# A change to a kernel

A Trainium2 kernel in raw Bass. Each change is traced through the code before it is run; then its result is given, and at the end why.

## The inputs

From the reference program:

~~~python
D_MODEL = 1024
BATCH = 1
SEQ = 512
DEPTH = 2
CHUNK = 64
RMS_EPS = 1e-6
S5_WIDTH = 512
S5_GROUP_CH = 16
S5_GROUPS = S5_WIDTH // S5_GROUP_CH
S5_STATE = 64
ML_HEADS = 4
ML_HEAD_DIM = 128
ML_WIDTH = ML_HEADS * ML_HEAD_DIM
ML_CONV = 4
AB_IN = S5_WIDTH + 3 * ML_WIDTH
AB_OUT = S5_WIDTH + ML_WIDTH
SWA_Q_HEADS = 16
SWA_KV_HEADS = 2
SWA_GROUP = SWA_Q_HEADS // SWA_KV_HEADS
SWA_HEAD_DIM = 64
SWA_WINDOW = 128
SWA_WIN_CHUNKS = SWA_WINDOW // CHUNK
SWA_QKV = (SWA_Q_HEADS + 2 * SWA_KV_HEADS) * SWA_HEAD_DIM
N_REL_BUCKETS = 32
REL_MAX_DIST = 128
D_FF = 2816
FFN_CONV = 3
N_EVEN = (DEPTH + 1) // 2
N_ODD = DEPTH // 2
kernel_name = 'hybrid_s5_mlstm_swa_convffn'
~~~

The reference program's inputs, by name, type and shape:

~~~text
x: float32 [1, 512, 1024]
rel_bias: float32 [32, 16]
norm_mix_g: float32 [2, 1024]
norm_ffn_g: float32 [2, 1024]
norm_final_g: float32 [1024]
ffn_w_up: float32 [2, 1024, 5632]
ffn_conv_w: float32 [2, 3, 2816]
ffn_conv_b: float32 [2, 2816]
ffn_w_down: float32 [2, 2816, 1024]
ab_w_in: float32 [1, 1024, 2048]
s5_log_dt: float32 [1, 32]
s5_a_re: float32 [1, 32, 64]
s5_a_im: float32 [1, 32, 64]
s5_b_re: float32 [1, 32, 64, 16]
s5_b_im: float32 [1, 32, 64, 16]
s5_c_re: float32 [1, 32, 16, 64]
s5_c_im: float32 [1, 32, 16, 64]
s5_d: float32 [1, 512]
s5_w_glu: float32 [1, 512, 512]
ml_conv_w: float32 [1, 4, 512]
ml_conv_b: float32 [1, 512]
ml_w_q: float32 [1, 4, 128, 128]
ml_w_k: float32 [1, 4, 128, 128]
ml_w_gates: float32 [1, 1536, 8]
ml_b_gates: float32 [1, 8]
ml_norm_g: float32 [1, 512]
ab_w_out: float32 [1, 1024, 1024]
swa_w_qkv: float32 [1, 1024, 1280]
swa_b_qkv: float32 [1, 1280]
swa_sinks: float32 [1, 16]
swa_w_o: float32 [1, 1024, 1024]
~~~

## The kernel

This version passes the check below. Parts that the changes do not touch are left out, as marked.

~~~python
from contextlib import ExitStack
import numpy as np
import concourse.bass as bass
from concourse import mybir
P = 128
SEQ = 512
DM = 1024
KB = DM // P
D_FF = 2816
FJ = D_FF // P
HEADS = 4
SB = SEQ // P
GROUPS, GCH, STATE = 32, 16, 64
PAIRS = GROUPS // 2
CH = P // GCH
NCH = SEQ // CH
SUP = 8
QH, AHD, WIN = 16, 64, 64
NC = SEQ // WIN
KW = 2 * WIN + 1
EPS = 1e-6
DEN_SCALE = EPS * P / DM
NUM_BANK = (6, 0, 6, 6)
Y_AFTER = ((), (), (0, 1), (2, 3))
EXPM_LOG = 10
T_IN, T_QK = 0, 16
T_YB = 17
T_GLU = 19
T_YA = 21
T_OUT = 23
T_UP = [27, 113]
T_DN = [T_UP[0] + 2 * FJ, T_UP[1] + 2 * FJ]
T_QKV = T_DN[0] + 3 * KB
NQKV = 10
T_WO = T_QKV + NQKV
T_END = T_DN[1] + 3 * KB
assert T_WO + KB == T_UP[1] and T_END % 2 == 1
O_IN, O_QK, O_GLU, O_OUT = 0, 16, 24, 28
O_UP = [36, 106]
O_DN = [O_UP[0] + 2 * FJ, O_UP[1] + 2 * FJ]
O_QKV = O_DN[0] + KB
O_WO = O_QKV + NQKV
assert O_WO + KB == O_UP[1]
RAWS, RING = 2, 4
IN_BANKS = 7
COLS = {}
def _col(name, n):
    COLS[name] = (sum(w for _, w in COLS.values()), n)
for _n, _w in (("g_mix0", KB), ("g_ffn0", KB), ("g_mix1", KB), ("g_ffn1", KB), ("g_fin", KB),
               ("fw0", 4 * FJ), ("fw1", 4 * FJ), ("mlw", 4 * HEADS), ("mlb", HEADS), ("mlg", HEADS),
               ("bqkv", NQKV), ("sink", QH // 2), ("bgate", 1), ("ddiag", GROUPS),
               ("ldt", PAIRS), ("are", PAIRS), ("aim", PAIRS), ("wg", 12 * 8)):
    _col(_n, _w)
NCOL = sum(w for _, w in COLS.values())
OUT_TILES = [T_YA, T_YA, T_YA + 1, T_YA + 1] + [T_OUT + k for k in range(4)]
OUT_SPLITS = [None, T_YA + RING, None, T_YA + 1 + RING] + [T_OUT + k + RING for k in range(4)]
WO_TILES = [T_WO + m for m in range(KB)]
WO_SPLITS = [T_WO + m + RING for m in range(KB)]
def used_count(t):
    return t + 1 if t < T_QK else t if t < T_GLU else t - 2
class Steps:
    def __init__(self, sem):
        self.sem, self.n, self.i, self.per = sem, 0, None, 0
    def up(self, ins):
        ins.then_inc(self.sem, 1)
        self.n += 1
    def value(self):
        return self.n if self.i is None else self.i * self.per + self.n
    def enter(self, i, per):
        self.i, self.per, self.base = i, per, self.n
    def leave(self, iters):
        assert self.n - self.base == self.per, (self.n - self.base, self.per)
        self.i, self.n = None, self.base + self.per * iters
def build(nc, wstream, xT, params, bc, consts, band, outT, u_scratch, y_scratch):
    f32, f32r = mybir.dt.float32, mybir.dt.float32r
    ACT, ALU, AX = mybir.ActivationFunctionType, mybir.AluOpType, mybir.AxisListType
    ctx = ExitStack()
    def sem(name):
        return ctx.enter_context(nc.semaphore(name))
    top = [nc.sbuf_base + (-nc.sbuf_base) % 64]
    def at(name, shape, offset, dt=f32):
        return nc.alloc_sbuf_tensor_at(name, shape, dt, offset=offset)
    def size(shape):
        return (int(np.prod(shape[1:])) * 4 + 63) // 64 * 64
    def sb(name, shape, dt=f32):
        o = top[0]
        top[0] += size(shape)
        return at(name, shape, o, dt)
# ... lines 89 to 91 left out
    xn_at = top[0]
# ... lines 93 to 95 left out
    ident, tri = con[:, 0, :], con[:, 1, :]
# ... lines 97 to 103 left out
    prm = sb("prm", [P, NCOL + 1])
    def col(name, j=0, parts=P):
        o = COLS[name][0] + j
        return prm[0:parts, o:o + 1]
    def cols(name, parts=P):
        o, n = COLS[name]
        return prm[0:parts, o:o + n]
    base = top[0]
    end = nc.sbuf_usable_end
    def plan(*items, start=base):
        o, out = start, []
        for name, shape, dt in items:
            out.append(at(name, shape, o, dt))
            o += size(shape)
        assert o <= end, (items[0][0], o - end)
        return out
# ... lines 120 to 126 left out
    (fre, fim, gre, gim, m1re, m1im, uc, uperm, xchi, xclo, sigo, xs, ksb) = plan(
        ("fre", F2, f32), ("fim", F2, f32), ("gre", F2, f32), ("gim", F2, f32),
        ("m1re", F2, f32), ("m1im", F2, f32), ("uc", [P, GROUPS, NCH], f32), ("uperm", [P, 4, SEQ], f32),
        ("xchi", [P, 4, SEQ], f32r), ("xclo", [P, 4, SEQ], f32r), ("sigo", [P, 4, SEQ], f32),
        ("xs", [P, 2, PAIRS, NCH + 1], f32), ("ksb", [P, GCH, GROUPS], f32))
# ... lines 132 to 134 left out
    qT = at("qT", [P, HEADS, SEQ], base + 4 * size(F2))
    kT = at("kT", [P, HEADS, SEQ], base + 5 * size(F2))
    vT = at("vT", [P, HEADS, SEQ], base + 6 * size(F2) + 8192)
# ... lines 138 to 144 left out
    bcp, xpad, cacc, xcf, ptmp, sm = plan(
        ("bcp", [P, 4, PAIRS * GCH], f32), ("xpad", [P, 3 + SEQ], f32), ("cacc", [P, SEQ], f32),
        ("xcf", [P, SEQ], f32), ("ptmp", [P, 4, 256], f32), ("sm", [P, 40, PAIRS], f32), start=tail)
    s5x_at = tail + 4096 + 2112 + 4096 + 4096 + 2560
    q_re, q_im = plan(("q_re", [P, SUP, PAIRS], f32), ("q_im", [P, SUP, PAIRS], f32),
                      start=s5x_at)
    keep_at = s5x_at + 1024
    acol, = plan(("acol", [P, SB, HEADS], f32), start=keep_at)
    qk2, aj2 = plan(("qk2", [P, 2 * PAIRS, SUP], f32), ("aj2", [P, 2 * PAIRS, SUP], f32), start=ssum_at)
    st1 = at("st1", [P, 2 * PAIRS, SUP], xn_at)
    st2 = at("st2", [P, 2 * PAIRS, SUP], xn_at + 1024)
    cdiag = at("cdiag", [P, 2, PAIRS, 2, GCH], xn_at + 4 * 2048)
    XD = [P, 2, PAIRS // 2, 2, NCH]
    xdiag = [at("xdiag0", XD, base + 6 * size(F2) + 8192), at("xdiag1", XD, xn_at + 8 * 2048)]
    hsq = at("hsq", [P, SEQ], xn_at + 2048)
    dsq = at("dsq", [P, 2, SEQ], xn_at + 2 * 2048)
    g8 = at("g8", [8, SEQ], xn_at + 6 * 2048)
    lf = at("lf", [HEADS, SEQ], xn_at + 7 * 2048)
    fcum = at("fcum", [HEADS, SEQ], xn_at + 14 * 2048)
    arow = at("arow", [HEADS, SEQ], xn_at + 15 * 2048)
    nmrow = at("nmrow", [HEADS, 2, SEQ], ssum_at - 4096)
    (aq, akd, avT, vwin, bandsb, sbuf2, pbuf, ptb, obuf, st) = plan(
        ("aq", [P, 8, SEQ], f32), ("akd", [P, 2, WIN + SEQ], f32), ("avT", [P, WIN + SEQ], f32),
        ("vwin", [P, NC, P], f32), ("bandsb", [P, 8, P], f32), ("sbuf2", [P, 2, 4, KW], f32),
        ("pbuf", [P, 4, 4, KW], f32), ("ptb", [P, 2, SEQ], f32), ("obuf", [P, 8, SEQ], f32),
        ("st", [P, 4, 3, 4], f32))
    assert base + 16384 + 2 * 2304 + 2304 + 2 * 4096 + 8 * 4096 + 16384 <= h_at
    outb = at("outb", [P, KB, SEQ], base)
    bank = [ctx.enter_context(nc.psum_tensor(f"bank{b}", [P, SEQ], f32)) for b in range(8)]
# ... lines 174 to 194 left out
    k_ready, k_copied, k_final, toep_clear, toep_built = (sem(n) for n in (
        "k_ready", "k_copied", "k_final", "toep_clear", "toep_built"))
    m1_ready, m1_copied = sem("m1_ready"), sem("m1_copied")
    s5in_ready, s5in_copied, scan_done = sem("s5in_ready"), sem("s5in_copied"), sem("scan_done")
    qk_ready, gates_ready, gates_copied, fsel_ready = (sem(n) for n in (
        "qk_ready", "gates_ready", "gates_copied", "fsel_ready"))
# ... lines 201 to 203 left out
        "acol_ready", "acol_copied", "vtok_ready", "vtok_copied"))
    nmb_ready, emb_ready, e_done, sc_ready, w_done, w_used = (sem(n) for n in (
        "nmb_ready", "emb_ready", "e_done", "sc_ready", "w_done", "w_used"))
    hsq_done, dsq_done, num_gated, floor_done, hms_ready, hms_added, hfac_done, yb_done = (sem(n) for n in (
        "hsq_done", "dsq_done", "num_gated", "floor_done", "hms_ready", "hms_added", "hfac_done", "yb_done"))
    y_ready, y_copied, y_saved, y_back, gelu_done = (sem(n) for n in (
        "y_ready", "y_copied", "y_saved", "y_back", "gelu_done"))
    gahi_done, galo_done, glu_ready, glusig_done, ya_done = (sem(n) for n in (
        "gahi_done", "galo_done", "glu_ready", "glusig_done", "ya_done"))
    x_back, cdiag_set, xdiag_zero, xdiag_set = (sem(n) for n in (
        "x_back", "cdiag_set", "xdiag_zero", "xdiag_set"))
    kdup_in = sem("kdup_in")
    qkv_done, vwin_ready, vwin_copied = sem("qkv_done"), sem("vwin_ready"), sem("vwin_copied")
    asc_ready, asc_read, asc_done, aexp_done, anorm_done, apt_ready, apt_copied, ao_ready, ao_copied = (sem(n) for n in (
        "asc_ready", "asc_read", "asc_done", "aexp_done", "anorm_done", "apt_ready", "apt_copied", "ao_ready", "ao_copied"))
    asum_inv = sem("asum_inv")
    out_done, out_saved = sem("out_done"), sem("out_saved")
    block = ctx.enter_context(nc.Block())
    def wait_tile_used(eng, t):
        if isinstance(t, tuple):
            eng.wait_ge(tile_used, t[1] * t[2] + used_count(t[0]))
        elif t == T_QK:
            eng.wait_ge(qk_ready, 8)
        elif t in (T_GLU, T_GLU + 1):
            eng.wait_ge(glu_ready, 2 * (t - T_GLU + 1))
        else:
            eng.wait_ge(tile_used, used_count(t))
    @block.sync
    def _(sp):
# ... lines 233 to 239 left out
        def load(t, s, need):
            sp.wait_ge(lo_done, need)
            sp.dma_start(raw[:, s, :], wstream[t]).then_inc(raw_in[s], 16)
        def loads(t0, t1):
            with sp.Fori(t0 // 2, t1 // 2) as r:
                need0, need1 = sp.snap(r * 2 - 1), sp.snap(r * 2)
                sp.wait_ge(lo_done, need0)
                sp.dma_start(raw[:, 0, :], pairs_of[r, 0]).then_inc(raw_in[0], 16)
                sp.wait_ge(lo_done, need1)
                sp.dma_start(raw[:, 1, :], pairs_of[r, 1]).then_inc(raw_in[1], 16)
# ... lines 250 to 255 left out
        for s in range(CH):
            src = u_scratch.rearrange("m (g i) s c -> i (m g) s c", i=GCH)[:, :, CH - 1 - s, :]
            sp.dma_start(uc[s * GCH:(s + 1) * GCH, :, :], src).then_inc(u_back, 16)
        loads(10, T_QK)
        load(T_QK, 0, T_QK - 1)
# ... lines 261 to 264 left out
        for t in range(CH):
            sp.dma_start(toep[(CH - 1 - t) * GCH:P, t, :, :],
                         ksb[0:(t + 1) * GCH, :, :]).then_inc(toep_built, 16)
        load(T_YA + 1, 0, T_YA)
        for half in range(2):
            sp.wait_ge(y_copied, 2 * half + 2)
            for s in range(CH):
                sp.dma_start(y_scratch.rearrange("g i s c -> s i g c")[s, :, 16 * half:16 * half + 16, :],
                             ysb[s * GCH:(s + 1) * GCH, 16 * half:16 * half + 16, :]).then_inc(y_saved, 16)
            sp.wait_ge(y_saved, 16 * CH * (half + 1))
            for m in (2 * half, 2 * half + 1):
                sp.dma_start(uperm[:, m, :], y_scratch.rearrange("(m g) i s c -> m (g i) (s c)", g=8)[m]
# ... lines 277 to 295 left out
    def _(pool):
        steps = Steps(pool_step)
        G = nc.gpsimd
        def do(ins):
            steps.up(ins)
        def settle():
            pool.wait_ge(pool_step, steps.value())
        G.memset(ones[:, :], 1.0)
        G.memset(prm[:, NCOL:NCOL + 1], EPS)
# ... lines 305 to 307 left out
        def sum_squares(first):
            for m in range(KB):
                add_square(KB * first + m, m)
        def add_square(n, m):
            pool.wait_ge(sq_done, n + 1)
            if m == 0:
                pool.wait_ge(mean_done, n // KB)
                G.tensor_copy(ssum[:, :], sq[:, m % 2, :]).then_inc(acc_done, 1)
            else:
                pool.wait_ge(acc_done, n)
                G.tensor_tensor(ssum[:, :], ssum[:, :], sq[:, m % 2, :], ALU.add).then_inc(acc_done, 1)
        pool.wait_ge(params_in, 16)
        S = [sm[:, j, :] for j in range(40)]
        lr, zr, zi, wr, wi, pr, pi, mr, mi, den, cr, ci = S[:12]
        T = S[12:16]
        li = cols("aim")
        def tt(o, a, b, op):
            do(G.tensor_tensor(o, a, b, op))
        def ts(o, a, s1, op0, s2=None, op1=ALU.bypass):
            if s2 is None:
                do(G.tensor_scalar(o, a, s1, None, op0))
            else:
                do(G.tensor_scalar(o, a, s1, s2, op0, op1))
        def cmul(orr, oi, ar, ai, br, bi, t):
            tt(t[0], ar, br, ALU.mult)
            tt(t[1], ai, bi, ALU.mult)
            tt(t[2], ar, bi, ALU.mult)
            tt(t[3], ai, br, ALU.mult)
            settle()
            tt(orr, t[0], t[1], ALU.subtract)
            tt(oi, t[2], t[3], ALU.add)
            settle()
# ... lines 340 to 368 left out
        settle()
        G.tensor_tensor(den, T[0], T[1], ALU.add).then_inc(lam_sq, 1)
        pool.wait_ge(lam_sq, 1)
        cmul(cr, ci, mr, mi, lr, wi, T)
# ... lines 373 to 378 left out
        def bro(ap, n):
            return ap.unsqueeze(1).to_broadcast([P, n, PAIRS])
# ... lines 381 to 385 left out
        B = [bcp[:, j, :].rearrange("p (a b) -> p a b", b=GCH) for j in range(4)]
        def wide(ap):
            return ap.unsqueeze(2).to_broadcast([P, PAIRS, GCH])
        def step_view(tensor, s):
            return tensor[:, :, s * GCH:(s + 1) * GCH]
# ... lines 391 to 396 left out
        settle()
        G.tensor_tensor(B[3], B[3], T3[0], ALU.subtract).then_inc(g_built, 1)
        pool.wait_ge(g_built, 1)
        pool.wait_ge(mean_done, 1)
# ... lines 401 to 410 left out
        ts(r2[:, 1, :, :], r2[:, 0, :, :], 1.0, ALU.mult)
        G.tensor_scalar(i2[:, 0, :, :], i2[:, 1, :, :], -1.0, None, ALU.mult).then_inc(prep_done, 1)
        pool.wait_ge(prep_done, 1)
        settle()
        pool.wait_ge(s5in_copied, 2)
        X = [xs[:, r, :, 1:NCH + 1].rearrange("p j (s i) -> p j s i", i=SUP) for r in range(2)]
        XX = xs[:, :, :, 1:NCH + 1].rearrange("p r j (s i) -> p (r j) s i", i=SUP)
        def axpy(dst, co, prev, a, b, shape):
            tt(a, co[0].to_broadcast(shape), prev[0], ALU.mult)
            half = [shape[0], PAIRS] + list(shape[2:])
            tt(b[:, 0:PAIRS], co[1][:, 0:PAIRS].to_broadcast(half), prev[1][1], ALU.mult)
            tt(b[:, PAIRS:], co[1][:, PAIRS:].to_broadcast(half), prev[1][0], ALU.mult)
            settle()
            tt(a, a, b, ALU.add)
            settle()
            tt(dst, dst, a, ALU.add)
            settle()
# ... lines 428 to 457 left out
    def _(act):
        steps = Steps(act_step)
        A = nc.scalar.activation
        def split_hi(t, i=0, per=0):
            act.wait_ge(raw_in[t % RAWS], i * (8 * per) + 16 * (t // RAWS + 1))
            if t >= RING:
                wait_tile_used(act, (t - RING, i, per) if per else t - RING)
            A(whi[:, t % RING, :], raw[:, t % RAWS, :], ACT.Copy).then_inc(hi_done, 1)
        def square(src, n, slot, i=0, per=0):
            if n >= 2:
                act.wait_ge(acc_done, i * per + n - 1)
            A(sq[:, slot, :], src, ACT.Square).then_inc(sq_done, 1)
        def root_mean_square(n):
            A(warm[:, :], prm[:, NCOL:NCOL + 1], ACT.Sqrt)
            act.wait_ge(mean_done, n + 1)
            if n:
                act.wait_ge(out_freed, (0, O_IN + 16, O_DN[0], O_WO, O_DN[1])[n])
            A(rstd[:, :], bank[7][:, :], ACT.Sqrt, bias=prm[:, NCOL:NCOL + 1]).then_inc(rms_done, 1)
        def operand_hi(src, g):
            for m in range(KB):
                A(xhi[:, m, :], src[:, m, :], ACT.Copy, scale=col(g, m)).then_inc(xhi_done, 1)
# ... lines 479 to 531 left out
        def decay(hd, s):
            act.wait_ge(nmb_ready, hd + 1)
            if hd:
                act.wait_ge(w_done, SB * (hd - 1) + s + 1)
            A(ebuf[:, s, P * s:], bank[2][:, P * s:], ACT.Exp, bias=acol[:, s, hd:hd + 1]).then_inc(e_done, 1)
        def head_squares(hd):
            act.wait_ge(w_used, SB * (hd + 1))
            if hd:
                act.wait_ge(hms_ready, hd)
            A(hsq[:, :], bank[NUM_BANK[hd]][:, :], ACT.Square).then_inc(hsq_done, 1)
            if hd >= 2:
                act.wait_ge(yb_done, hd - 1)
            A(dsq[:, hd % 2, :], bank[NUM_BANK[hd] + 1][:, :], ACT.Square, scale=DEN_SCALE ** 0.5).then_inc(dsq_done, 1)
        def head_factor(hd):
            act.wait_ge(hms_added, hd + 1)
            steps.up(A(dsq[:, hd % 2, :], dsq[:, hd % 2, :], ACT.Ln, scale=float(DM // P)))
            act.wait_ge(act_step, steps.value())
            A(dsq[:, hd % 2, :], dsq[:, hd % 2, :], ACT.Exp, scale=-0.5).then_inc(hfac_done, 1)
        def head_hi(hd):
            act.wait_ge(o_scaled, hd + 1)
            A(xhi[:, 4 + hd, :], hb[:, hd % 2, :], ACT.Copy).then_inc(ybhi_done, 1)
        def s5_output(q):
            act.wait_ge(y_ready, q + 1)
            A(ysb[:, 8 * q:8 * q + 8, :],
              bank[q % 2][:, :].rearrange("p (g c) -> p g c", c=NCH), ACT.Copy).then_inc(y_copied, 1)
        def s5_states():
            act.wait_ge(scan_done, 1)
            act.wait_ge(xdiag_zero, 1)
            for half in range(2):
                for r in range(2):
                    A(xdiag[half][0:STATE, r, :, 0, :], xs[0:STATE, r, 8 * half:8 * half + 8, 0:NCH],
                      ACT.Copy).then_inc(xdiag_set, 1)
# ... lines 564 to 584 left out
        for half in range(2):
            act.wait_ge(y_back, 16 * 2 * (half + 1))
            for m in (2 * half, 2 * half + 1):
                A(uperm[:, m, :], uperm[:, m, :], ACT.Gelu_apprx_tanh).then_inc(gelu_done, 1)
# ... lines 589 to 591 left out
        for half in range(2):
            split_hi(T_YA + half)
        def gate(m):
            act.wait_ge(glu_ready, m + 1)
            A(gsig[:, m, :], bank[4 + m][:, :], ACT.Sigmoid).then_inc(glusig_done, 1)
        def gated_hi(m):
            act.wait_ge(out_freed, O_GLU + m + 1)
            A(xhi[:, m, :], yaf[:, m, :], ACT.Copy).then_inc(yahi_done, 1)
# ... lines 600 to 608 left out
        def residual_squares(splits, o0, n, g):
            for m in range(KB):
                if m < KB - 1 and splits[m]:
                    split_hi(splits[m])
                act.wait_ge(out_freed, o0 + m + 1)
                if m == KB - 1:
                    operand_hi(h, g)
                square(h[:, m, :], KB * n + m, m % 2)
            split_hi(splits[-1])
# ... lines 618 to 629 left out
            def down(i, last):
                for s in range(12):
                    if not (last and s >= 8):
                        split_hi(d0 + s + RING, i, 12)
                    if s % 3 == 2:
                        m = s // 3
                        act.wait_ge(out_freed, i * 4 + (O_DN[l] + m + 1))
                        square(h[:, i * 4 + s // 3, :], KB * n + s // 3, (s // 3) % 2, i, 4)
                        if l == 0:
                            o = COLS["g_mix1"][0] + m
                            A(xhi[:, i * 4 + m, :], h[:, i * 4 + m, :], ACT.Copy,
                              scale=prm[:, bass.ds(i * 4 + o, 1)]).then_inc(xhi_done, 1)
# ... lines 642 to 691 left out
    def _(dve):
        steps = Steps(dve_step)
        V = nc.vector
        def settle():
            dve.wait_ge(dve_step, steps.value())
        def split_lo(t, i=0, per=0):
            dve.wait_ge(hi_done, i * per + (t + 1))
            V.tensor_tensor(wlo[:, t % RING, :], raw[:, t % RAWS, :], whi[:, t % RING, :].bitcast(f32),
                            ALU.subtract).then_inc(lo_done, 1)
        def operand_lo(src, g, k):
            for m in range(KB):
                dve.wait_ge(xhi_done, KB * k + m + 1)
                V.scalar_tensor_tensor(out=xlo[:, m, :], in0=src[:, m, :], scalar=col(g, m),
                                       in1=xhi[:, m, :].bitcast(f32), op0=ALU.mult,
                                       op1=ALU.subtract).then_inc(xlo_done, 1)
        def row_factor(n):
            dve.wait_ge(rms_done, n + 1)
            V.reciprocal(rstd[:, :], rstd[:, :]).then_inc(rstd_done, 1)
            dve.wait_ge(rstd_done, n + 1)
        dve.wait_ge(params_in, 16)
        for t in range(RING):
            dve.wait_ge(x_in[t], 16)
            for m in (2 * t, 2 * t + 1):
                dve.wait_ge(xhi_done, m + 1)
                V.scalar_tensor_tensor(out=xlo[:, m, :], in0=xin[:, m, :], scalar=col("g_mix0", m),
                                       in1=xhi[:, m, :].bitcast(f32), op0=ALU.mult,
                                       op1=ALU.subtract).then_inc(xlo_done, 1)
            split_lo(t)
        for m in range(KB):
            dve.wait_ge(sq_done, m + 1)
            if m:
                dve.wait_ge(acc_done, m)
                V.tensor_tensor(ssum[:, :], ssum[:, :], sq[:, m % 2, :], ALU.add).then_inc(acc_done, 1)
            else:
                V.tensor_copy(ssum[:, :], sq[:, 0, :]).then_inc(acc_done, 1)
# ... lines 727 to 731 left out
        for t in range(16):
# ... lines 733 to 743 left out
            elif t < 8:
# ... lines 745 to 759 left out
                V.tensor_tensor(xclo[:, m, :], xcf[:, :], xchi[:, m, :].bitcast(f32),
                                ALU.subtract).then_inc(xclo_done, 1)
            elif t < 12:
                if m == 0:
                    dve.wait_ge(u_saved, 16)
                V.tensor_tensor(vT[:, m, :], src[:, :], rstd[:, :], ALU.mult).then_inc(out_freed, 1)
            else:
                V.tensor_tensor(sigo[:, m, :], src[:, :], rstd[:, :], ALU.mult).then_inc(out_freed, 1)
# ... lines 768 to 779 left out
        def read_out(s):
            pw, pv = (q[:, s, :].unsqueeze(2).to_broadcast([P, PAIRS, GCH]) for q in (q_re, q_im))
            for o, a, b in zip(T4, (c_re, c_im, c_im, c_re), (pw, pv, pw, pv)):
                steps.up(V.tensor_tensor(o, a, b, ALU.mult))
            settle()
            steps.up(V.tensor_tensor(fre[:, :, s * GCH:(s + 1) * GCH], T4[0], T4[1], ALU.add))
            steps.up(V.tensor_tensor(fim[:, :, s * GCH:(s + 1) * GCH], T4[2], T4[3], ALU.subtract))
            settle()
        for s in range(3):
            read_out(s)
        for b in range(8):
            dve.wait_ge(qk_ready, b + 1)
            V.tensor_copy((qT if b < 4 else kT)[:, b % 4, :], bank[b % 4][:, :]).then_inc(out_freed, 1)
        split_lo(T_QK + RING)
        for s in range(3, CH):
            read_out(s)
        dve.wait_ge(gates_ready, 1)
        V.tensor_scalar(g8[:, :], bank[4][0:8, :], col("bgate", 0, 8), None, ALU.add).then_inc(gates_copied, 1)
        dve.wait_ge(lnf_done, 1)
        steps.up(V.scalar_tensor_tensor(out=lf[:, :], in0=bank[5][0:HEADS, :], scalar=0.0, in1=lf[:, :],
                                        op0=ALU.min, op1=ALU.subtract))
        settle()
        steps.up(V.tensor_tensor_scan(fcum[:, :], ones[0:HEADS, 0:1].to_broadcast([HEADS, SEQ]), lf[:, :], 0.0,
                                      ALU.mult, ALU.add))
        settle()
        steps.up(V.tensor_tensor(arow[:, :], g8[0:HEADS, :], fcum[:, :], ALU.subtract))
        settle()
        steps.up(V.tensor_tensor_scan(lf[:, :], arow[:, :], arow[:, :], 0.0, ALU.max, ALU.max))
        settle()
        V.tensor_tensor(nmrow[:, 1, :], lf[:, :], fcum[:, :], ALU.add).then_inc(sum_rows, 1)
        V.tensor_scalar(nmrow[:, 0, :], lf[:, :], -1.0, None, ALU.mult).then_inc(rows_done, 1)
        dve.wait_ge(acol_ready, 1)
        V.tensor_copy(acol[:, :, :], bank[4][:, 0:SB * HEADS].rearrange("p (s h) -> p s h", h=HEADS)
                      ).then_inc(acol_copied, 1)
        dve.wait_ge(k_ready, 1)
        V.tensor_copy(ksb[:, :, :], bank[6][:, :].rearrange("p (g i) -> p i g", i=GCH)).then_inc(k_copied, 1)
        skip = cacc[0:GCH, :].rearrange("p (i g) -> p i g", i=GCH)
        steps.up(V.tensor_tensor(skip, ident[0:GCH, 0:GCH].unsqueeze(2).to_broadcast([GCH, GCH, GROUPS]),
                                 cols("ddiag", GCH).unsqueeze(1).to_broadcast([GCH, GCH, GROUPS]), ALU.mult))
        dve.wait_ge(k_copied, 1)
        settle()
        V.tensor_tensor(ksb[0:GCH, :, :], ksb[0:GCH, :, :], skip, ALU.add).then_inc(k_final, 1)
        def weights(k):
            hd, s = k // SB, k % SB
            dve.wait_ge(e_done, k + 1)
            diag = ebuf[:, s, P * s:P * (s + 1)]
            steps.up(V.scalar_tensor_tensor(out=diag, in0=diag, scalar=1.0, in1=tri, op0=ALU.min, op1=ALU.mult))
            settle()
            dve.wait_ge(sc_ready, k + 1)
            if k >= 2:
                dve.wait_ge(w_used, k - 1)
            V.scalar_tensor_tensor(out=wbuf[:, k % 2, 0:SEQ - P * s], in0=bank[4 + k % 2][:, 0:SEQ - P * s],
                                   scalar=float(P) ** -0.5, in1=ebuf[:, s, P * s:],
                                   op0=ALU.mult, op1=ALU.mult).then_inc(w_done, 1)
        def head_gate(hd):
            dve.wait_ge(hsq_done, hd + 1)
            V.tensor_tensor(hb[:, hd % 2, :], bank[NUM_BANK[hd]][:, :], sigo[:, hd, :], ALU.mult).then_inc(num_gated, 1)
            dve.wait_ge(emb_ready, hd + 1)
            dve.wait_ge(dsq_done, hd + 1)
            V.scalar_tensor_tensor(out=dsq[:, hd % 2, :], in0=bank[3][:, :], scalar=DEN_SCALE,
                                   in1=dsq[:, hd % 2, :], op0=ALU.mult, op1=ALU.max).then_inc(floor_done, 1)
        def head_sum(hd):
            dve.wait_ge(hms_ready, hd + 1)
            dve.wait_ge(floor_done, hd + 1)
            V.tensor_tensor(dsq[:, hd % 2, :], dsq[:, hd % 2, :], bank[3][:, :], ALU.add).then_inc(hms_added, 1)
        def head_scale(hd):
            dve.wait_ge(num_gated, hd + 1)
            dve.wait_ge(hfac_done, hd + 1)
            V.tensor_tensor(hb[:, hd % 2, :], hb[:, hd % 2, :], dsq[:, hd % 2, :], ALU.mult).then_inc(o_scaled, 1)
        def head_lo(hd):
            dve.wait_ge(ybhi_done, hd + 1)
            V.tensor_tensor(xlo[:, 4 + hd, :], hb[:, hd % 2, :], xhi[:, 4 + hd, :].bitcast(f32),
                            ALU.subtract).then_inc(yb_done, 1)
        for m in range(HEADS):
            dve.wait_ge(sigo_done, m + 1)
# ... lines 855 to 857 left out
        for hd in range(HEADS):
# ... lines 859 to 867 left out
            if hd == 2:
                dve.wait_ge(scan_done, 1)
                dve.wait_ge(xdiag_zero, 1)
                for half in range(2):
                    for r in range(2):
                        V.tensor_copy(xdiag[half][STATE:P, r, :, 1, :],
                                      xs[STATE:P, r, 8 * half:8 * half + 8, 0:NCH]).then_inc(xdiag_set, 1)
            if hd + 1 < HEADS:
                weights(SB * (hd + 1))
# ... lines 877 to 882 left out
        for m in range(4):
            dve.wait_ge(gahi_done, m + 1)
            V.tensor_tensor(xlo[:, m, :], uperm[:, m, :], xhi[:, m, :].bitcast(f32),
                            ALU.subtract).then_inc(galo_done, 1)
        for half in range(2):
            wait_tile_used(dve, T_YB + half)
            split_lo(T_YA + half)
        def gated_lo(m):
            dve.wait_ge(yahi_done, m + 1)
            V.tensor_tensor(xlo[:, m, :], yaf[:, m, :], xhi[:, m, :].bitcast(f32),
                            ALU.subtract).then_inc(ya_done, 1)
        def gated(m):
            dve.wait_ge(glusig_done, m + 1)
            V.tensor_tensor(yaf[:, m, :].rearrange("p (c s) -> p c s", s=CH),
                            uperm[:, m, :].rearrange("p (s c) -> p c s", s=CH),
                            gsig[:, m, :].rearrange("p (s c) -> p c s", s=CH), ALU.mult).then_inc(out_freed, 1)
# ... lines 899 to 907 left out
        def residual(tiles, splits, o0, g, n):
            for m in range(KB):
                wait_tile_used(dve, tiles[m])
                if m < KB - 1 and splits[m]:
                    split_lo(splits[m])
                V.tensor_tensor(h[:, m, :], h[:, m, :], bank[(o0 + m) % 4][:, :], ALU.add).then_inc(out_freed, 1)
            dve.wait_ge(out_freed, o0 + KB)
            operand_lo(h, g, n)
            split_lo(splits[-1])
            row_factor(n)
        def mlp(l):
            t0, d0, fw = T_UP[l], T_DN[l], "fw%d" % l
            V.memset(gpad[:, 0:2], 0.0)
            with dve.Fori(0, FJ // 2) as i:
                steps.enter(i, 4)
                for jj in range(2):
                    j = FJ * l + jj
                    def tap(k):
                        o = COLS[fw][0] + FJ * k + jj
                        return prm[:, bass.ds(i * 2 + o, 1)]
# ... lines 928 to 939 left out
                    V.scalar_tensor_tensor(out=cbuf[:, :], in0=gpad[:, 0:SEQ], scalar=tap(0),
                                           in1=cbuf[:, :], op0=ALU.mult, op1=ALU.add).then_inc(conv_done, 1)
                    wait_tile_used(dve, (t0 + 2 * jj + 1, i, 4))
                    split_lo(t0 + 2 * jj + 1 + RING, i, 4)
# ... lines 944 to 949 left out
                    V.tensor_tensor(alo[:, i * 2 + jj, :], abuf[:, :], ahi[:, i * 2 + jj, :].bitcast(f32),
                                    ALU.subtract).then_inc(alo_done, 1)
            steps.leave(FJ // 2)
            def down(i, last):
                for s in range(12):
# ... lines 955 to 957 left out
                    if s % 3 == 2:
                        m = s // 3
                        V.tensor_tensor(h[:, i * 4 + m, :], h[:, i * 4 + m, :], bank[(O_DN[l] + m) % 4][:, :],
                                        ALU.add).then_inc(out_freed, 1)
                        if l == 0:
                            o = COLS["g_mix1"][0] + m
                            dve.wait_ge(out_freed, i * 4 + (O_DN[0] + m + 1))
                            dve.wait_ge(xhi_done, i * 4 + (2 * KB + m + 1))
                            V.scalar_tensor_tensor(
                                out=xlo[:, i * 4 + m, :], in0=h[:, i * 4 + m, :],
                                scalar=prm[:, bass.ds(i * 4 + o, 1)], in1=xhi[:, i * 4 + m, :].bitcast(f32),
                                op0=ALU.mult, op1=ALU.subtract).then_inc(xlo_done, 1)
            if l == 0:
                with dve.Fori(0, 2) as i:
# ... lines 972 to 982 left out
        for m in range(NQKV):
# ... lines 984 to 1000 left out
            dst = avT[:, WIN:] if m == 1 else aq[:, m - 2, :]
            V.tensor_tensor(dst, src[:, :], rstd[:, :], ALU.mult).then_inc(out_freed, 1)
            dve.wait_ge(out_freed, O_QKV + m + 1)
            V.tensor_scalar(dst, dst, col("bqkv", m), None, ALU.add).then_inc(qkv_done, 1)
        dve.wait_ge(band_in, 16)
        for kv in range(2):
            steps.up(V.tensor_copy(sbuf2[:, kv, :, KW - 1], cols("sink")[:, 4 * kv:4 * kv + 4]))
        def scores(w):
# ... lines 1009 to 1014 left out
            V.scalar_tensor_tensor(
                out=s4, in0=bank[4 + w % 2][:, :].rearrange("p (j k) -> p j k", k=P), scalar=float(AHD) ** -0.5,
                in1=bandsb[:, 4 * kv:4 * kv + 4, :], op0=ALU.mult, op1=ALU.add).then_inc(asc_read, 1)
            dve.wait_ge(asc_read, w + 1)
            if c == 0:
# ... lines 1020 to 1024 left out
            settle()
            V.tensor_scalar(nmx, nmx, -1.0, None, ALU.mult).then_inc(asc_done, 1)
        def invert(w):
            dve.wait_ge(aexp_done, w + 1)
            V.reciprocal(st[:, w % 4, 2, :], st[:, w % 4, 1, :]).then_inc(asum_inv, 1)
# ... lines 1030 to 1034 left out
        for m in range(KB):
            dve.wait_ge(oahi_done, m + 1)
            V.tensor_tensor(xlo[:, m, :], obuf[:, m, :], xhi[:, m, :].bitcast(f32),
                            ALU.subtract).then_inc(oalo_done, 1)
        residual(WO_TILES, WO_SPLITS, O_WO, "g_ffn1", 3)
        mlp(1)
# ... lines 1041 to 1045 left out
    def _(pe):
        MM = nc.tensor.matmul
        def block3(dst, slot, b, rhi, rlo, start, stop):
            wh, wl = whi[:, slot, b * P:(b + 1) * P], wlo[:, slot, b * P:(b + 1) * P]
            MM(dst, wh, rhi, start=start, stop=False)
            MM(dst, wh, rlo, start=False, stop=False)
            return MM(dst, wl, rhi, start=False, stop=stop)
        def product(t, o, i=0, per=0, fresh=None):
            pe.wait_ge(lo_done, i * per + (t + 1))
            if o >= 4:
                pe.wait_ge(out_freed, i * per + (o - 3))
            for b in range(KB):
                if fresh is not None:
                    pe.wait_ge(fresh[0], fresh[1] + b + 1)
                ins = block3(bank[o % 4][:, :], t % RING, b, xhi[:, b, :], xlo[:, b, :], b == 0, b == KB - 1)
            ins.then_inc(tile_used, 1)
        def mean(n):
            pe.wait_ge(acc_done, KB * (n + 1))
            MM(bank[7][:, :], mean_w[:, :], ssum[:, :], start=True, stop=True).then_inc(mean_done, 1)
        def transpose(dst, src, k):
            return nc.tensor.transpose(dst, src, ident[0:k, 0:k])
        pe.wait_ge(consts_set, 1)
# ... lines 1068 to 1089 left out
        pe.wait_ge(g_built, 1)
        for b in range(8):
            if b >= 2:
                pe.wait_ge(m1_copied, b - 1)
            for k in range(4):
                ins = transpose(bank[5 + b % 2][:, k * P:(k + 1) * P],
                                (gre if b < 4 else gim)[:, 4 * (b % 4) + k, :], P)
            ins.then_inc(m1_ready, 1)
        pe.wait_ge(m1_copied, 8)
        pe.wait_ge(u_back, 16 * CH)
        pe.wait_ge(rstd_done, 1)
        for r, m1 in enumerate((m1re, m1im)):
            for g in list(range(0, GROUPS, 2)) + list(range(1, GROUPS, 2)):
                p0, j = STATE * (g % 2), g // 2
                ins = MM(bank[4 + 2 * r + j // 8][p0:p0 + STATE, (j % 8) * NCH:(j % 8 + 1) * NCH],
                         m1[:, j, p0:p0 + STATE], uc[:, g, :], start=True, stop=True)
            ins.then_inc(s5in_ready, 1)
        pe.wait_ge(lo_done, T_QK + 1)
        pe.wait_ge(xclo_done, HEADS)
        for b in range(8):
            pe.wait_ge(out_freed, max(O_QK, O_QK + b - 3))
            block3(bank[b % 4][:, :], T_QK % RING, b, xchi[:, b % 4, :], xclo[:, b % 4, :], True,
                   True).then_inc(qk_ready, 1)
        pe.wait_ge(s5in_copied, 2)
        for hd in range(HEADS):
            if hd >= 2:
                pe.wait_ge(vtok_copied, hd - 1)
            for s in range(SB):
                ins = transpose(bank[6 + hd % 2][:, s * P:(s + 1) * P], vT[:, hd, s * P:(s + 1) * P], P)
            ins.then_inc(vtok_ready, 1)
        pe.wait_ge(out_freed, O_QK + 8)
        for k in range(12):
            ins = MM(bank[4][0:8, :], cols("wg")[:, 8 * k:8 * k + 8], (qT, kT, vT)[k % 3][:, k // 3, :],
                     start=k == 0, stop=k == 11)
        ins.then_inc(gates_ready, 1)
        pe.wait_ge(gates_copied, 1)
        MM(bank[5][0:HEADS, :], ident[0:8, HEADS:8], g8[:, :], start=True, stop=True).then_inc(fsel_ready, 1)
        pe.wait_ge(vtok_copied, HEADS)
        pe.wait_ge(cdiag_set, 2)
        for j in range(PAIRS):
            dst = bank[6][:, 2 * j * GCH:2 * (j + 1) * GCH]
            for r, g in enumerate((gre, gim)):
                ins = MM(dst, g[:, j, :], cdiag[:, r, j, :, :].rearrange("p f i -> p (f i)"),
                         start=r == 0, stop=r == 1)
        ins.then_inc(k_ready, 1)
        pe.wait_ge(rows_done, 1)
        for s in range(SB):
            ins = transpose(bank[4][:, s * HEADS:(s + 1) * HEADS], arow[:, s * P:(s + 1) * P], HEADS)
        ins.then_inc(acol_ready, 1)
        def broadcast_row(hd, row):
            pick = ident[0:HEADS, hd:hd + 1].to_broadcast([HEADS, P])
            if row == 0:
                pe.wait_ge(e_done, SB * hd) if hd else None
            else:
                pe.wait_ge(hms_added, hd) if hd else None
            MM(bank[2 + row][:, :], pick, nmrow[:, row, :], start=True, stop=True).then_inc(
                (nmb_ready, emb_ready)[row], 1)
        def head_scores(k):
            hd, s = k // SB, k % SB
            if k >= 2:
                pe.wait_ge(w_done, k - 1)
            MM(bank[4 + k % 2][:, 0:SEQ - P * s], kT[:, hd, s * P:(s + 1) * P], qT[:, hd, s * P:],
               start=True, stop=True).then_inc(sc_ready, 1)
        def mean_square(hd):
            pe.wait_ge(hsq_done, hd + 1)
            pe.wait_ge(floor_done, hd + 1)
            MM(bank[3][:, :], mean_w[:, :], hsq[:, :], start=True, stop=True).then_inc(hms_ready, 1)
        def s5_output(q):
            pe.wait_ge(toep_built, 16 * CH)
# ... lines 1159 to 1170 left out
        broadcast_row(0, 0)
        pe.wait_ge(k_copied, 1)
        head_scores(0)
        head_scores(1)
        pe.wait_ge(emrow_done, 1)
        for hd in range(HEADS):
            for s in range(SB):
# ... lines 1178 to 1184 left out
                MM(bank[NUM_BANK[hd]][:, P * s:], vtok[:, hd, s, :], w, start=s == 0, stop=s == SB - 1)
                MM(bank[NUM_BANK[hd] + 1][:, P * s:], ones[:, :], w, start=s == 0, stop=s == SB - 1).then_inc(w_used, 1)
                if k + 2 < SB * HEADS:
                    head_scores(k + 2)
# ... lines 1189 to 1210 left out
        for half in range(2):
            pe.wait_ge(galo_done, 2 * (half + 1))
            for m in range(4):
                for b in (2 * half, 2 * half + 1):
# ... lines 1215 to 1301 left out
def _tile(w):
    k = w.shape[0] // P
    return w.reshape(k, P, P).transpose(1, 0, 2).reshape(P, k * P)
def _tiles(w):
    return [_tile(w[:, c:c + P]) for c in range(0, w.shape[1], P)]
def _columns(v):
    return v.reshape(-1, P).T
def _bucket():
    rel = (np.arange(2 * WIN)[None, :] - WIN) - np.arange(WIN)[:, None]
    n = np.abs(rel)
    scaled = np.log(np.maximum(n, 1) / 8) / np.log(128 / 8) * 8
    large = np.minimum(8 + scaled.astype(np.int32), 15)
    return (rel > 0).astype(np.int32) * 16 + np.where(n < 8, n, large)
def kernel(**inputs):
# ... lines 1316 to 1323 left out
    stream.append(np.concatenate(blocks, axis=1))
    glu = _tiles(a["s5_w_glu"][0])
    out = _tiles(a["ab_w_out"][0])
    half = 4 * P
# ... lines 1328 to 1331 left out
    def mlp(l):
        up = _tiles(a["ffn_w_up"][l])
        out = []
        for j in range(FJ):
            out += [up[j], up[FJ + j]]
        for w in _tiles(a["ffn_w_down"][l]):
            for k0, k1 in ((0, 8), (8, 15), (15, FJ)):
                part = w[:, k0 * P:k1 * P]
                out.append(np.concatenate([part, np.zeros((P, (8 - k1 + k0) * P), f32)], axis=1))
        return out
# ... lines 1342 to 1351 left out
    def pairs(v):
        v = v.reshape((PAIRS, P) + v.shape[2:])
        return np.moveaxis(v, 0, 1)
    prm = np.zeros((P, NCOL), f32)
    def put(name, v):
        o, n = COLS[name]
        assert v.shape[1] == n, name
        prm[:v.shape[0], o:o + n] = v
# ... lines 1360 to 1362 left out
    put("g_ffn1", _columns(a["norm_ffn_g"][1]))
    put("g_fin", _columns(a["norm_final_g"]))
    for l in range(2):
        put("fw%d" % l, np.concatenate([_columns(a["ffn_conv_w"][l][k]) for k in range(3)]
                                       + [_columns(a["ffn_conv_b"][l])], axis=1))
    put("mlw", np.stack([_columns(a["ml_conv_w"][0][k]) for k in range(4)], axis=2).reshape(P, 4 * HEADS))
    put("mlb", _columns(a["ml_conv_b"][0]))
    put("mlg", _columns(a["ml_norm_g"][0]))
    put("bqkv", _columns(bqkv[order]))
    put("sink", np.repeat(a["swa_sinks"][0].reshape(QH // 2, 2).T, WIN, axis=0))
    put("bgate", a["ml_b_gates"][0].reshape(8, 1))
    put("ddiag", a["s5_d"][0].reshape(GROUPS, GCH).T)
    put("ldt", pairs(np.repeat(a["s5_log_dt"][0][:, None], STATE, axis=1)))
    put("are", pairs(a["s5_a_re"][0]))
    put("aim", pairs(a["s5_a_im"][0]))
    put("wg", a["ml_w_gates"][0].reshape(12, P, 8).transpose(1, 0, 2).reshape(P, 96))
    bc = np.stack([pairs(a["s5_b_re"][0]), pairs(a["s5_b_im"][0]),
                   pairs(a["s5_c_re"][0].transpose(0, 2, 1)), pairs(a["s5_c_im"][0].transpose(0, 2, 1))], axis=1)
    bc = np.ascontiguousarray(bc.reshape(P, 4, PAIRS * GCH))
    consts = np.stack([np.eye(P, dtype=f32), np.triu(np.ones((P, P), f32))], axis=1)
    band = a["rel_bias"][_bucket()]
    band = band.transpose(2, 0, 1).reshape(QH // 2, 2 * WIN, 2 * WIN).transpose(1, 0, 2)
    xT = a["x"][0].T.reshape(KB, P, SEQ).transpose(1, 0, 2)
    nc = bacc.Bacc("TRN2", target_bir_lowering=False, num_devices=1)
    dt = mybir.dt.float32
    arrays = {"wstream": wstream, "xT": xT, "params": prm, "bc": bc, "consts": consts, "band": band}
    arrays = {k: np.ascontiguousarray(v) for k, v in arrays.items()}
    aps = {k: nc.dram_tensor(k, v.shape, dt, kind="ExternalInput").ap() for k, v in arrays.items()}
    outT = nc.dram_tensor("outT", (P, KB, SEQ), dt, kind="ExternalOutput").ap()
    u_scratch = nc.dram_tensor("u_scratch", (4, P, CH, NCH), dt, kind="Internal").ap()
    y_scratch = nc.dram_tensor("y_scratch", (GROUPS, GCH, CH, NCH), dt, kind="Internal").ap()
# ... lines 1394 to 1398 left out
~~~

## The check

Each version is built for the chip and then run in the instruction-level simulator with its race detector on. The run must end, and the outputs must be finite and agree with the reference within bounds. A version can fail by a data race, a semaphore race, a deadlock, NaN or inf, wrong values, a read of memory that it has not written, or a refusal by the build. The simulator fills memory that was never written with NaN and refuses most reads of bytes that still belong to an earlier tile.

## Change 1, to the kernel above

~~~diff
--- before.py
+++ after.py
@@ -158,7 +158,7 @@
     xdiag = [at("xdiag0", XD, base + 6 * size(F2) + 8192), at("xdiag1", XD, xn_at + 8 * 2048)]
     hsq = at("hsq", [P, SEQ], xn_at + 2048)
     dsq = at("dsq", [P, 2, SEQ], xn_at + 2 * 2048)
-    g8 = at("g8", [8, SEQ], xn_at + 6 * 2048)
+    g8 = at("g8", [104, SEQ], xn_at + 6 * 2048)
     lf = at("lf", [HEADS, SEQ], xn_at + 7 * 2048)
     fcum = at("fcum", [HEADS, SEQ], xn_at + 14 * 2048)
     arow = at("arow", [HEADS, SEQ], xn_at + 15 * 2048)
@@ -213,6 +213,7 @@
     x_back, cdiag_set, xdiag_zero, xdiag_set = (sem(n) for n in (
         "x_back", "cdiag_set", "xdiag_zero", "xdiag_set"))
     kdup_in = sem("kdup_in")
+    kt_copied, kt_ready = sem("kt_copied"), sem("kt_ready")
     qkv_done, vwin_ready, vwin_copied = sem("qkv_done"), sem("vwin_ready"), sem("vwin_copied")
     asc_ready, asc_read, asc_done, aexp_done, anorm_done, apt_ready, apt_copied, ao_ready, ao_copied = (sem(n) for n in (
         "asc_ready", "asc_read", "asc_done", "aexp_done", "anorm_done", "apt_ready", "apt_copied", "ao_ready", "ao_copied"))
@@ -794,7 +795,7 @@
         for s in range(3, CH):
             read_out(s)
         dve.wait_ge(gates_ready, 1)
-        V.tensor_scalar(g8[:, :], bank[4][0:8, :], col("bgate", 0, 8), None, ALU.add).then_inc(gates_copied, 1)
+        V.tensor_scalar(g8[:, :], bank[4][0:104, :], col("bgate", 0, 104), None, ALU.add).then_inc(gates_copied, 1)
         dve.wait_ge(lnf_done, 1)
         steps.up(V.scalar_tensor_tensor(out=lf[:, :], in0=bank[5][0:HEADS, :], scalar=0.0, in1=lf[:, :],
                                         op0=ALU.min, op1=ALU.subtract))
@@ -802,7 +803,8 @@
         steps.up(V.tensor_tensor_scan(fcum[:, :], ones[0:HEADS, 0:1].to_broadcast([HEADS, SEQ]), lf[:, :], 0.0,
                                       ALU.mult, ALU.add))
         settle()
-        steps.up(V.tensor_tensor(arow[:, :], g8[0:HEADS, :], fcum[:, :], ALU.subtract))
+        dve.wait_ge(fsel_ready, 2)
+        steps.up(V.tensor_tensor(arow[:, :], bank[4][0:HEADS, :], fcum[:, :], ALU.subtract))
         settle()
         steps.up(V.tensor_tensor_scan(lf[:, :], arow[:, :], arow[:, :], 0.0, ALU.max, ALU.max))
         settle()
@@ -812,7 +814,9 @@
         V.tensor_copy(acol[:, :, :], bank[4][:, 0:SB * HEADS].rearrange("p (s h) -> p s h", h=HEADS)
                       ).then_inc(acol_copied, 1)
         dve.wait_ge(k_ready, 1)
-        V.tensor_copy(ksb[:, :, :], bank[6][:, :].rearrange("p (g i) -> p i g", i=GCH)).then_inc(k_copied, 1)
+        V.tensor_copy(xcf[:, :], bank[6][:, :]).then_inc(kt_copied, 1)
+        dve.wait_ge(kt_ready, 1)
+        V.tensor_copy(ksb[:, :, :], bank[7][:, :].rearrange("p (g i) -> p i g", i=GCH)).then_inc(k_copied, 1)
         skip = cacc[0:GCH, :].rearrange("p (i g) -> p i g", i=GCH)
         steps.up(V.tensor_tensor(skip, ident[0:GCH, 0:GCH].unsqueeze(2).to_broadcast([GCH, GCH, GROUPS]),
                                  cols("ddiag", GCH).unsqueeze(1).to_broadcast([GCH, GCH, GROUPS]), ALU.mult))
@@ -1099,7 +1103,7 @@
         pe.wait_ge(u_back, 16 * CH)
         pe.wait_ge(rstd_done, 1)
         for r, m1 in enumerate((m1re, m1im)):
-            for g in list(range(0, GROUPS, 2)) + list(range(1, GROUPS, 2)):
+            for g in range(GROUPS):
                 p0, j = STATE * (g % 2), g // 2
                 ins = MM(bank[4 + 2 * r + j // 8][p0:p0 + STATE, (j % 8) * NCH:(j % 8 + 1) * NCH],
                          m1[:, j, p0:p0 + STATE], uc[:, g, :], start=True, stop=True)
@@ -1119,23 +1123,34 @@
             ins.then_inc(vtok_ready, 1)
         pe.wait_ge(out_freed, O_QK + 8)
         for k in range(12):
-            ins = MM(bank[4][0:8, :], cols("wg")[:, 8 * k:8 * k + 8], (qT, kT, vT)[k % 3][:, k // 3, :],
-                     start=k == 0, stop=k == 11)
+            q = k % 4
+            ins = MM(bank[4][32 * q:32 * q + 8, :], cols("wg")[:, 8 * k:8 * k + 8],
+                     (qT, kT, vT)[k % 3][:, k // 3, :], start=k < 4, stop=k >= 8)
         ins.then_inc(gates_ready, 1)
         pe.wait_ge(gates_copied, 1)
-        MM(bank[5][0:HEADS, :], ident[0:8, HEADS:8], g8[:, :], start=True, stop=True).then_inc(fsel_ready, 1)
+        for half, dst in ((1, bank[5]), (0, bank[4])):
+            for q in range(4):
+                ins = MM(dst[0:HEADS, :], ident[32 * q:32 * q + 8, 32 * q + 4 * half:32 * q + 4 * half + HEADS],
+                         g8[32 * q:32 * q + 8, :], start=q == 0, stop=q == 3)
+            ins.then_inc(fsel_ready, 1)
         pe.wait_ge(vtok_copied, HEADS)
         pe.wait_ge(cdiag_set, 2)
-        for j in range(PAIRS):
-            dst = bank[6][:, 2 * j * GCH:2 * (j + 1) * GCH]
+        for jb in range(4):
             for r, g in enumerate((gre, gim)):
-                ins = MM(dst, g[:, j, :], cdiag[:, r, j, :, :].rearrange("p f i -> p (f i)"),
-                         start=r == 0, stop=r == 1)
+                for q in range(4):
+                    j = 4 * jb + q
+                    ins = MM(bank[6][32 * q:32 * q + 32, jb * P:(jb + 1) * P],
+                             cdiag[:, r, j, :, :].rearrange("p f i -> p (f i)"), g[:, j, :],
+                             start=jb == 0 and r == 0, stop=jb == 3 and r == 1)
         ins.then_inc(k_ready, 1)
         pe.wait_ge(rows_done, 1)
         for s in range(SB):
             ins = transpose(bank[4][:, s * HEADS:(s + 1) * HEADS], arow[:, s * P:(s + 1) * P], HEADS)
         ins.then_inc(acol_ready, 1)
+        pe.wait_ge(kt_copied, 1)
+        for jb in range(4):
+            ins = transpose(bank[7][:, jb * P:(jb + 1) * P], xcf[:, jb * P:(jb + 1) * P], P)
+        ins.then_inc(kt_ready, 1)
         def broadcast_row(hd, row):
             pick = ident[0:HEADS, hd:hd + 1].to_broadcast([HEADS, P])
             if row == 0:
~~~

### Trace

1. Hunks in order.
 - `g8` grows from 8 to 104 partitions at `xn_at + 6 * 2048`.
 - Semaphores `kt_copied`, `kt_ready` are added.
 - DVE adds `bgate` over `bank[4][0:104, :]`.
 - DVE waits `fsel_ready` 2 and takes the input gate from `bank[4][0:HEADS, :]`.
 - The k kernel goes bank 6 → `xcf` → PE transposes → bank 7 → `ksb`.
 - The s5in loop order changes to `range(GROUPS)`.
 - The gate matmuls spread over four column tiles of bank 4.
 - The selection becomes two groups of four K=8 matmuls, into bank 5, then bank 4.
 - The k matmuls swap operands and use four column tiles of bank 6.
 - Four transposes into bank 7 are added.

2. `g8` space. It still takes 512 × 4 = 2048 bytes per partition, now on partitions 0 to 103. `cdiag` takes 2·16·2·16·4 = 4096 bytes from `xn_at + 8192`, so it ends at `xn_at + 12288`, where `g8` starts. `lf` starts at `xn_at + 14336`, where `g8` ends. `dsq` ends at `xn_at + 8192`. Printed neighbours do not overlap it.

3. Does the 104-row read meet unwritten PSUM? The gate matmuls write rows 0–7, 32–39, 64–71 and 96–103. Rows between them hold older data. The s5in matmuls for r=0, j=0..7 wrote bank 4 on rows 0–63 and 64–127, columns (j % 8)·64 up to 512, so every element has been written. PE waits `s5in_copied` 2 before going on, so that data has been read. The extra rows are finite and the selection never uses them. `prm` is `np.zeros`, and `put` fills only 8 rows of `bgate`, so rows 32–39 and the other partial sums get a bias of zero.

4. s5in order. g=0 goes to rows 0–63, g=1 to rows 64–127, same columns, and so on; the last is g=31 under both orders. Each has `start=True, stop=True`, so clearing another group's bits loses nothing. K is 128 throughout: these are different column tiles, which the Trainium skill's PSUM page lets access one bank together on disjoint partitions. Its TensorE page has matmuls completing in program order, so the increment on g=31 covers g=30.

5. Gate matmuls. k=0,1,2,3 start at partitions 0,32,64,96; k=4..7 accumulate; k=8..11 stop. A start clears one bank × quadrant, and each q owns its quadrant. With K=128 all use the full row range, so only column tiles differ. The sum over q is k=0..11 exactly once. `gates_ready` rides k=11, the last.

6. Selection arithmetic. For half=1, q=2: `ident[64:72, 68:72]` has a one where row 64+k equals column 68+m, so it picks `g8` row 68+m, the forget gates. Half=0 picks rows 64+m, the input gates. The four q terms sum the partials and include the bias once. The numerical result is right if the four writes accumulate in turn.

7. Where do those four matmuls sit in the array? Their operands are `ident[32 * q:32 * q + 8, ...]` and `g8[32 * q:32 * q + 8, :]`, so each contracts 8 partitions starting at 0, 32, 64, 96. These are four different row tiles. All write `dst[0:HEADS, :]`: partitions 0–3, columns 0–511 of bank 5, then of bank 4. `start=q == 0, stop=q == 3` makes them one accumulation group. Between q=0 and q=1 there is no wait, no semaphore increment, nothing but the next `MM`; `then_inc(fsel_ready, 1)` comes only after q=3.

8. Does queue order close step 7? The PSUM page says different row tiles cannot access the same PSUM bank at the same time, that software must synchronise them, and that two such writes into one bank × quadrant raise a collision (error at 4 or more fp32 columns per matmul). Here N is 512. The row-tile packing figures put starts about 4 ns apart with N=512 streams overlapping, so four accumulating writes to the same elements are in flight together. Completion in program order does not separate overlapping streams. Nothing printed orders them. This stands as a PSUM bank conflict, for half=1 first and half=0 again.

9. The old code had one K=8 matmul there, so no such pair existed. Whether the detector models row-tile conflicts cannot be read from the kernel; the hardware hazard itself is plain.

10. Bank 4 reuse. PE waits `gates_copied` before the half=0 group overwrites bank 4. DVE waits `fsel_ready` 2 before reading it; the value goes to 1 after bank 5 and 2 after bank 4. The transposes of `arow` into bank 4 wait `rows_done`, issued after `settle()` on the `arow` subtraction. `lnf_done` concerns bank 5 only. No cycle: PE reaches both increments without needing anything later from DVE.

11. k matmuls. For q=1, jb=0: r=0 starts rows 32–63 of bank 6, clearing that quadrant's bits over the whole bank; r=1 accumulates. At jb=1, r=0 has no start, finds clear bits in columns 128–255 and overwrites; r=1 adds. At jb=3, r=1 stops. M is 2·16 = 32, N is 128, K is 128: column tiles only. `cdiag_set` 2 is still waited, and `vtok_copied` 4 frees bank 6.

12. Layout. Row 32q+16f+i, column 128jb+x holds what was formerly at row x, column 32j+16f+i with j=4jb+q. Transposing block jb puts it at bank 7 row x, column 128jb+32q+16f+i = 32j+16f+i. This matches the view `"p (g i) -> p i g"`.

13. `xcf`. Its size is 2048 bytes, next to `cacc` in the plan. DVE's last printed reader is the `xclo` subtraction, and PE waits `xclo_done` 4 before producing work that leads to `k_ready`, so the copy follows the reads. The `xchi` producer and the hidden aliases at the tail are left out and not judged. PE reads `xcf` only after `kt_copied` 1.

14. Bank 7. Its last users, the vtok transposes, are covered by `vtok_copied` HEADS. Its next writer is the head 0 denominator at `NUM_BANK[0] + 1`; PE first passes `pe.wait_ge(k_copied, 1)`, and that increment now rides the bank 7 read. The chain `k_ready` → `kt_copied` → `kt_ready` → `k_copied` runs alternately between PE and DVE. PE's `rows_done` and DVE's `acol_ready` waits lie before it on both sides, so it closes without deadlock.

15. Weighing. Layout, biases, semaphores and bank reuse all close on printed lines. What remains open is the selection group: four different row tiles accumulating into partitions 0–3 of one bank, with no wait between them, on every schedule. The forecast is a PSUM conflict reported as a race at the bank 5 group. The main doubt is whether the check's detector treats back-to-back TensorE writes as ordered.

Verdict before the run: it fails with a data race (chance of passing: 42 in 100).

### Result

The version failed with a data race.

~~~text
PsumBankConflict: PSUM bank conflict (core 0): PE WRITE(bank5) and the earlier PE WRITE(bank5) both use PSUM bank 5, partitions 0-31, and nothing orders them: the earlier instruction is PE instruction #546 and engine PE is only synchronized with PE instructions through #545. PSUM collision: two Tensor Engine matmuls from different row tiles (stationary operands at SBUF partitions 0 and 32, tiling mode 32x32) write the same PSUM bank quadrant (partitions 0-3 and 0-3) without ordering. The PE array runs different row tiles of one tiling mode concurrently; on trn2 this is NRT error 1004 (PSUM_COLLISION) at 4 or more fp32 columns per matmul and silently wrong sums at 1-2 columns.
Prior Instruction I-4013 :  PE Matmult wait:S[gates_copied]>=1 out=[dt.float32@bank5_set:[[512, 4], [1, 512]]] in=[dt.float32@g8_113_set:[[512, 8], [1, 512]], dt.float32@con_54_set+4:[[256, 8], [1, 4]]] start_tensor_calc=True stop_tensor_calc=False tile_size=(32, 32) tile_position=(0, 0) 
Current Instruction I-4014 :  PE Matmult out=[dt.float32@bank5_set:[[512, 4], [1, 512]]] in=[dt.float32@g8_113_set+16384:[[512, 8], [1, 512]], dt.float32@con_54_set+8228:[[256, 8], [1, 4]]] start_tensor_calc=False stop_tensor_calc=False tile_size=(32, 32) tile_position=(32, 0) 
~~~

## Trying a fix

Steps 7 and 8 found this fault. PE #546 (I-4013) has tile position (0, 0) and I-4014 has (32, 0); both write bank 5, partitions 0-3. A repair must keep all four selection matmuls, for bank 5 and bank 4 alike, on one row tile.

~~~diff
--- before.py
+++ after.py
@@ -1131,6 +1131,6 @@
         for half, dst in ((1, bank[5]), (0, bank[4])):
             for q in range(4):
-                ins = MM(dst[0:HEADS, :], ident[32 * q:32 * q + 8, 32 * q + 4 * half:32 * q + 4 * half + HEADS],
-                         g8[32 * q:32 * q + 8, :], start=q == 0, stop=q == 3)
+                ins = MM(dst[0:HEADS, :], ident[0:104, 32 * q + 4 * half:32 * q + 4 * half + HEADS],
+                         g8[:, :], start=q == 0, stop=q == 3)
             ins.then_inc(fsel_ready, 1)
         pe.wait_ge(vtok_copied, HEADS)
~~~

Each matmul now contracts partitions 0 to 103, so all eight use the full row range and no pair comes from different row tiles. The identity columns still pick rows 32q + 4half + m; all other rows of g8 meet zeros. This needs those rows finite, as the old bank 4 contents should be. The open risks are a hidden user of g8's new rows or of xcf, and a fault further on, in the k matmuls or the bank 7 transposes. They look smaller than the fault cured. Chance of passing: 79 in 100.

The patched version passed the check.

The run confirms that the whole patched version passes, also with the extra rows of `g8` in the sums; it was not run on a chip. The patch cures the fault with no added wait: four matmuls still sum each bank's partials, now on one row tile. It gives up the K=8 contractions on separate row tiles. The bank 4 group is mended by the same line; no run tested it alone. One row tile is not the only repair, as the "must" above has it: a semaphore wait between the matmuls, or an output quadrant or bank of its own for each, would also keep these writes apart.

## Why change 1 failed

The deciding rule comes from the Trainium skill's PSUM page: matmuls from different row tiles must not write one bank quadrant at once, and software must order them. Before the change a single K=8 matmul did the selection, so it had no partner from another row tile. For such writes of 512 fp32 columns the skill gives a collision error on a chip; the changed kernel was not run on one.

The trace in hindsight. The forecast was right, and steps 7 and 8 decided it.

Step 14 has one false detail: "PE's `rows_done` and DVE's `acol_ready` waits lie before it on both sides". On PE the `k_ready` increment comes before the `rows_done` wait, which lies between it and the `kt_copied` wait. DVE raises `rows_done` before waiting for `acol_ready` and `k_ready`, so no deadlock follows.

The failing run settles the doubt of steps 9 and 15: the checker does model row-tile conflicts. The passing run of the patched version bears out step 3 in what the patch needs: the rows between the partials are readable and finite, since they now enter the sums times zero. Step 10's remark that `lnf_done` "concerns bank 5 only" rests on unprinted ScalarE lines, so step 15 says too much when it has bank reuse close on printed lines. Step 13 left hidden aliases open, and the check of the patched version reported none.

To carry over. When matmuls of one tiling mode contract operands on different row tiles, check whether they write one PSUM bank quadrant with no wait between them, whether or not they accumulate and whether or not their columns overlap. Splitting by output partitions, as the gate matmuls here do, changes only the column tile.
